# A change to a kernel

A Trainium2 kernel in raw Bass. Each change is traced through the code before it is run; then its result is given, and at the end why.

## The inputs

From the reference program:

~~~python
D_MODEL = 1024
BATCH = 1
SEQ = 512
DEPTH = 2
EPS = 1e-6
D_FF = 4 * D_MODEL
CONV_CH = D_MODEL // 2
CONV_WIDTH = 31
ATTN_HEAD_DIM = 64
ATTN_HEADS = (D_MODEL // 2) // ATTN_HEAD_DIM
ATTN_WIDTH = ATTN_HEADS * ATTN_HEAD_DIM
MOBA_BLOCK = 256
MOBA_TOP_K = 3
MOBA_Q_CHUNK = 32
AB_IN_WIDTH = 2 * CONV_CH + 3 * ATTN_WIDTH
AB_OUT_WIDTH = CONV_CH + ATTN_WIDTH
LRU_WIDTH = D_MODEL
LRU_HEADS = 8
LRU_BLOCK = LRU_WIDTH // LRU_HEADS
LRU_CONV_WIDTH = 4
LRU_C = 8.0
N_EVEN = (DEPTH + 1) // 2
N_ODD = DEPTH // 2
CHUNK = 64
N_META = 16
ROPE_THETA = 10000.0
A_HEADS = 4
A_DK = 128
A_DV = 128
A_CONV = 4
B_HEADS = 4
B_DH = 128
IDX_HEADS = 8
IDX_DIM = 64
TOPK_MAX = 256
TOPK_DIV = 4
Q_BLOCK = 64
D_FF_2 = 2816
FFN_CONV = 3
A_WIDTH = A_HEADS * A_DV
B_WIDTH = B_HEADS * B_DH
IN_SPLITS = (A_HEADS * A_DK, A_HEADS * A_DK, A_WIDTH, A_WIDTH, A_HEADS, A_HEADS,
             B_WIDTH, B_DH, B_DH, IDX_HEADS * IDX_DIM, IDX_DIM, IDX_HEADS)
IN_COLS = sum(IN_SPLITS)
def setup_inputs(seed=0):
    out = dict(first_inputs(seed))
    for name, value in second_inputs(seed + 1).items():
        if name != "x":
            out[name + "_2"] = value
    return out
def setup_inputs(seed=0):
    import zlib
    import numpy as np
    out = dict(_drawn_inputs(seed))
    spreads = {}
    factors = {'ab_ln_g': 3.021,
     'ab_ln_b': 5.101,
     'c_b_r': 8.0,
     'c_b_i': 8.0,
     'a_out_norm_2': 5.944,
     'q_norm_2': 8.0,
     'k_norm_2': 8.0,
     'kidx_norm_2': 5.868,
     'norm_ffn_2': 2.877}
    for name, (base, spread) in spreads.items():
        noise = np.random.default_rng([zlib.crc32(name.encode()), seed]).standard_normal(out[name].shape)
        drawn = base * np.exp(spread * noise) if base else spread * noise
        out[name] = __import__('jax').numpy.asarray(drawn.astype(out[name].dtype))
    for name, factor in factors.items():
        out[name] = (out[name] * factor).astype(out[name].dtype)
    return out
~~~

## The kernel

This version passes the check below. Parts that the changes do not touch are left out, as marked.

~~~python
import math
import concourse.bass as bass
from concourse import mybir
F32 = mybir.dt.float32
F32R = mybir.dt.float32r
ALU = mybir.AluOpType
ACT = mybir.ActivationFunctionType
AX = mybir.AxisListType
P = 128
D = 1024
KT = D // P
SEQ = 512
META = 16
T = SEQ + META
HALF = T // 2
# ... lines 16 to 18 left out
CONV_W = 31
HEADS = 8
DH = 64
# ... lines 22 to 69 left out
    for s, slot in enumerate(FILL):
# ... lines 71 to 77 left out
W_SLOTS = 4
# ... lines 79 to 86 left out
def feed_steps(stage):
    chunks, gated = chunks_of(stage), stage.startswith("layer")
    order = [("whole", 0, n) for n in range((2 if gated else 1) * whole_tiles(stage))]
# ... lines 90 to 97 left out
SUMS = ("s1", "s2", "s4", "s3")
LATER = 2
LOWS = 4
# ... lines 101 to 103 left out
    def column(name, layer, col, rows=range(KT)):
# ... lines 105 to 131 left out
        for half in range(2):
# ... lines 133 to 145 left out
        for kind, m in FILLERS:
# ... lines 147 to 167 left out
    for stage in STAGES:
# ... lines 169 to 171 left out
class Order:
    def __init__(self, plan, starts):
        self.ops, self.op_of, self.place = [], {}, []
        self.feeds, self.lag = {}, {}
        self.turned = []
        place, late, p = 0, 0, 0
        in_ring = [0] * (2 * W_SLOTS)
        def add(kind, piece, part, halves=1):
# ... lines 180 to 188 left out
        for stage, end in zip(STAGES, ends):
# ... lines 190 to 198 left out
            first, begin, kept, pair, pairs = p, len(self.ops), None, 0, []
            for what, e, n in steps:
# ... lines 201 to 212 left out
                else:
# ... lines 214 to 217 left out
                    if kept:
                        add(FACTORS[6], *kept)
                        kept = None
            whole = sum(what == "whole" for what, _, _ in steps)
            downs = 2 * sum(what == "down" for what, _, _ in steps)
            self.feeds[stage] = {"first": first, "whole": whole, "ops": range(begin + whole, len(self.ops)),
                                 "downs": downs, "pairs": pair, "pieces": pairs, "end": p}
            late += whole + downs - pieces
# ... lines 226 to 241 stand in the diff
        return n + ([0] + [late for first, late in self.lag.items() if first < n])[-1]
    def slot(self, p):
        return self.place[self.op_of[p]] // 2
    def half(self, o):
        return self.place[o] // 2, KT // 2 * P * (self.place[o] % 2)
    def parts_of(self, p):
        return [n for n, (kind, piece, _) in enumerate(self.ops)
                if (piece == p and kind in ("whole", "down", "a11", "a12")) or (piece == p - 1 and kind == "a22")]
PAD = 4
# ... lines 251 to 266 left out
class Counts:
# ... lines 268 to 270 left out
    def made(self, sem):
        self.seen[sem.name] = self.seen.get(sem.name, 0) + 1
        self.latest = (sem, self.seen[sem.name])
        return 1
    def mine(self):
        return self.latest
    def next(self, sem, n=1):
        self.seen[sem.name] = self.seen.get(sem.name, 0) + n
        return self.seen[sem.name]
# ... lines 280 to 283 left out
        self.nc, self.at, self.end = nc, start, end
    def take(self, name, shape, dtype=F32):
        size = 4 * math.prod(shape[1:])
        at = self.at
        self.at = at + -(-size // 32) * 32
# ... lines 289 to 291 left out
ROW_PAIRS, ROW_WIDE = 6, 32
# ... lines 293 to 303 left out
    out, at = {}, 0
# ... lines 305 to 312 left out
def build(nc, stream, xt, vec1, vec2, const1, const2, dist, lru_w, meta, saved_x, out):
    plan, starts = weight_plan()
    pieces = len(plan)
    order = Order(plan, starts)
# ... lines 317 to 324 left out
    wl = fixed.take("w_lo", [P, W_SLOTS, KT * P], F32R)
    scale = fixed.take("norm_scale", [P, T])
# ... lines 327 to 329 left out
    ub = ubp[:, :, PAD:]
# ... lines 331 to 340 left out
    def vec2_(layer, name, n=0, count=1):
# ... lines 342 to 353 left out
    th = mlp.take("token_sum_hi", [P, 4, KT // 2, HALF], F32R)
    place = mlp.at
    tl = mlp.take("token_sum_lo", [P, 4, KT // 2, HALF], F32R)
    tf = Area(nc, place, end).take("token_sum", [P, 4, KT // 2, HALF])
    weight_sum = mlp.take("weight_sum", [P, 3, KT // 2 * P])
    kept_product = mlp.take("kept_product", [P, 3, HALF])
    c8 = mlp.take("lru_rate", [P, 6, KT])
# ... lines 361 to 412 left out
    rest.at = W + 3 * TILES4 + 7 * 4 * A_HEADS * P
# ... lines 414 to 451 left out
        n, step = (SOLVED, 1) if u else (A_HEADS, P // SMALL)
# ... lines 453 to 465 left out
    w_hi, w_lo, w_used = sem("w_hi_ready"), sem("w_lo_ready"), sem("w_product_done")
    w_sum, product_kept, pair_out = sem("weight_sum_ready"), sem("product_kept"), sem("pair_out_of_psum")
    t_sum, t_ready = sem("token_sums_ready"), sem("token_sum_lo_ready")
    taken = sem("acc_taken")
    act_seq, dve_seq = sem("act_steps"), sem("dve_steps")
    sq_ready, sq_added, ss_full, root_ready = sem("square_ready"), sem("square_added"), sem("square_sum_full"), sem("root_ready")
    n_hi, n_ready = sem("n_or_token_sum_hi_ready"), sem("n_ready")
# ... lines 473 to 476 left out
    cent_ready, var_full, ln_root = sem("centred_then_lru_rate"), sem("variance_full"), sem("ln_root_then_lru_rate_exp")
# ... lines 478 to 495 left out
    abe_in, abe_out = sem("rates_in"), sem("rates_exp")
# ... lines 497 to 515 left out
    meta_landed = sem("meta_landed")
    uout_full = sem("unit_out_full")
    x_saved, gate_kept = sem("x_saved"), sem("first_gate_ready")
    meta_gained, both_sums, x_root = sem("meta_gained"), sem("ln_scaled_then_both_sums_ready"), sem("x_root_ready")
# ... lines 520 to 527 stand in the diff
        return a.rearrange("p (s t) -> p s t", s=2)
    def pieces_of(p):
        return len(plan[p][2])
# ... lines 531 to 548 left out
    def width_of(o):
        kind, p, _ = order.ops[o]
        return P * (pieces_of(p) if kind == "whole" else pieces_of(p) // 2)
    def weights_of(o):
        kind, p, part = order.ops[o]
        half = KT // 2 * P
# ... lines 555 to 558 left out
        if kind in ("a11", "a12"):
# ... lines 560 to 564 left out
    def halves_of(stage):
        if stage.startswith("mlp"):
            return [slice(META + SEQ // 2 * s, META + SEQ // 2 * (s + 1)) for s in range(2)]
        return [slice(HALF * s, HALF * (s + 1)) for s in range(2)]
# ... lines 569 to 572 left out
    def _(sp):
# ... lines 574 to 616 left out
        for p in range(RAW_SLOTS, pieces):
            q = p - RAW_SLOTS
            last = order.parts_of(q)[-1]
            if order.ops[last][0] == "down":
                sp.wait_ge(w_hi, last + 1)
# ... lines 622 to 631 left out
        for k in range(KT):
            sp.wait_ge(taken, evicted(pieces) - KT + k + 1)
            sp.dma_start(out[P * k:P * k + P, :], x[:, k, ROW]).then_inc(stored, 16)
# ... lines 635 to 658 stand in the diff
        at = {"piece": 0, "both": False, "block": 0, "evicted": 0}
        def product(job, hi, lo, cols, wait=None):
            p = at["piece"]
# ... lines 662 to 688 left out
        def both_square_sums():
# ... lines 690 to 692 left out
            pe.matmul(aux[:, 2, 0:HALF], ones, ub[:, 0, HALF:T], start=True, stop=True).then_inc(ss_full, 1)
# ... lines 694 to 722 left out
        def first_product():
            o = acc[:, bank_of(0), :]
            pe.wait_ge(w_hi, 1)
# ... lines 726 to 737 left out
        def mixer0():
# ... lines 739 to 756 left out
            def scores(n):
# ... lines 758 to 760 left out
                for hh in range(2):
                    half = slice(DH * hh, DH * hh + DH)
# ... lines 763 to 801 left out
            for n in range(ATTN_STEPS + 2):
# ... lines 803 to 827 left out
                if n == 15:
                    pe.wait_ge(ln_root, 1)
# ... lines 830 to 841 left out
        def mixer1():
# ... lines 843 to 860 left out
            first = at["piece"]
# ... lines 862 to 873 left out
        def pairs_and_downs(stage, cols):
            feed, parts = order.feeds[stage], halves_of(stage)
            width = parts[0].stop - parts[0].start
            hidden, sums, kept, out = c.at(h_ready), c.at(t_ready), c.at(product_kept), c.at(pair_out)
            done = evicted(feed["first"] + feed["whole"])
            low, high = slice(0, KT // 2), slice(KT // 2, KT)
            downs = [(e, 2 * n + part) for what, e, n in feed_steps(stage) if what == "down" for part in range(2)]
            tiles = [z for _, z in chunks_of(stage)]
            d = 0
            def banded(o, bank, hi, lo, opens):
                slot, at_ = order.half(o)
                for b in range(KT // 2):
                    for i, (w, v) in enumerate(((wh, hi), (wh, lo), (wl, hi))):
                        mm = pe.matmul(aux[:, bank, 0:width], w[:, slot, at_ + P * b:at_ + P * b + P], v[:, b, :],
                                       start=(opens and b == 0 and i == 0), stop=(b == KT // 2 - 1 and i == 2),
                                       skip_group_check=True)
                mm.then_inc(w_used, 1)
# ... lines 891 to 897 stand in the diff
                    if u >= 2:
                        pe.wait_ge(pair_out, out + 4 * (u - 1))
                    banded(o, X_BANK[u % 2], nh[:, low, parts[0]], nl[:, low, parts[0]], True)
                elif kind == "s1":
# ... lines 902 to 928 left out
                else:
                    e, m = downs[d]
                    slot, at_ = order.half(o)
# ... lines 932 to 936 left out
                    for b in range(n):
                        if m == 0:
                            pe.wait_ge(h_ready, hidden + tiles[e] - n + b + 1)
                        for i, (w, v) in enumerate(((wh, hid_hi), (wh, hid_lo), (wl, hid_hi))):
                            lhs = w[:, slot, at_ + P * b:at_ + P * b + P]
                            if cols == SEQ:
                                into = banks if wide_ else banks[:, 0, :]
# ... lines 944 to 1217 left out
        def slot(s):
# ... lines 1219 to 1320 left out
        for stage in STAGES:
# ... lines 1322 to 1330 left out
    def _(act):
        c = Counts()
        at = {"piece": 0, "split": 0, "squared": False, "high": 0}
        def split_one():
            o = at["split"]
            kind, p, u = order.ops[o]
            slot, at_ = order.half(o)
# ... lines 1338 to 1368 left out
        def high(k, gains, s):
# ... lines 1370 to 1439 left out
        def mixer0():
# ... lines 1441 to 1461 left out
            def copy_spread(pair):
                act.wait_ge(ri_full, c.next(ri_full))
                act.activation(qs[:, pair, :], acc[:, 1, :], ACT.Copy).then_inc(spread_copied, c.made(spread_copied))
            def y_high(tile, src):
                act.activation(y0_hi[tile], src, ACT.Copy).then_inc(y_hi, c.made(y_hi))
# ... lines 1467 to 1471 left out
            for n in range(ATTN_STEPS + 2):
# ... lines 1473 to 1496 left out
                if n == 12:
                    for i in range(4):
                        act.wait_ge(cent_ready, c.next(cent_ready))
                        act.activation(zpad[:, i, 0:SEQ], cv[:, i, :], ACT.Square).then_inc(vtok_ready, c.made(vtok_ready))
                if n == 13:
                    act.wait_ge(var_full, 1)
                    act.activation(rt[:, 0:SEQ], acc[:, 3, :], ACT.Sqrt, scale=1.0 / CONV_CH, bias=eps[:, 0:1])\
                        .then_inc(ln_root, c.made(ln_root))
# ... lines 1505 to 1507 left out
                if n == 16:
                    for i in range(4):
# ... lines 1510 to 1512 left out
                        act.wait_ge(*c.mine())
# ... lines 1514 to 1517 left out
        def mixer1():
# ... lines 1519 to 1541 left out
            def high_of(h):
                act.wait_ge(oz_ready, c.next(oz_ready))
                act.activation(y1_hi[h], xc[:, h, :], ACT.Copy).then_inc(y_hi, c.made(y_hi))
            job()
            job()
            act.wait_ge(cent_ready, 6)
            for h in range(KT):
                job()
                gates_of(h)
                if h == 3:
                    act.wait_ge(*c.mine())
# ... lines 1553 to 1577 left out
            high_of(5)
            job()
            gelu(7)
# ... lines 1581 to 1592 stand in the diff
            act.wait_ge(w_used, o + 1)
            if u:
                act.wait_ge(pair_out, c.at(pair_out) + 4 * (u - 1) + (1, 3, 2)[n])
            bank = Z_BANK if kind == "s1" else X_BANK[u % 2]
            act.activation(kept_product[:, n, 0:width], aux[:, bank, 0:width], ACT.Copy)\
                .then_inc(product_kept, c.made(product_kept))
        def mlp1(layer):
# ... lines 1600 to 1602 left out
            def hidden_high(tile):
                e = tile // 4
                act.wait_ge(h_sq, c.next(h_sq))
                act.activation(hid_hi[:, e % 2, tile - chunks[e][0], ROW], sb_[:, tile % 2, 0:SEQ], ACT.Copy)\
                    .then_inc(h_hi, c.made(h_hi))
# ... lines 1608 to 1620 stand in the diff
                split_before(o)
                if kind == "a11":
# ... lines 1623 to 1628 stand in the diff
                        hidden_high(feed["whole"] + 2 * pair + since // 2 - 1)
            c.next(pair_out, 4 * feed["pairs"])
            at["piece"] = feed["end"]
# ... lines 1632 to 1644 left out
        def last_downs_twice(feed):
            act.wait_ge(meta_gained, 2)
            act.activation(nh[:, :, 0:META], meta_n[:, :, :], ACT.Copy).then_inc(n_hi, c.made(n_hi))
# ... lines 1648 to 1653 left out
        def layer(l):
# ... lines 1655 to 1666 left out
            def square_of(t, into, after):
                if after:
                    act.wait_ge(dsq_used, summed + after)
                act.activation(into, t, ACT.Square).then_inc(dsq_ready, c.made(dsq_ready))
            def gain(t, name):
                act.activation(t, t, ACT.Copy, scale=vec(name)).then_inc(gained, c.made(gained))
# ... lines 1673 to 1698 left out
            act.activation(gt[:, 4, :], gt[:, 3, :], ACT.Exp, scale=-1.0).then_inc(act_seq, c.made(act_seq))
            act.activation(gt[:, 9, 0:4], vec("a_log_2", 0, 4), ACT.Exp).then_inc(act_seq, c.made(act_seq))
# ... lines 1701 to 1763 left out
            act.activation(vtok[:, 4, :], aux[:, 1, 0:P], ACT.Copy).then_inc(vtok_ready, c.made(vtok_ready))
# ... lines 1765 to 1768 left out
            act.activation(gt[:, 5, :], gt[:, 3, :], ACT.Exp).then_inc(act_seq, c.made(act_seq))
            act.activation(gt[:, 6, :], gt[:, 4, :], ACT.Exp).then_inc(abe_out, c.made(abe_out))
# ... lines 1771 to 1782 left out
            for h in range(4):
                act.activation(oh[:, 4 + h, :], ob[:, h, :], ACT.Copy).then_inc(o_hi, c.made(o_hi))
            for m in range(1, KEPT):
                job()
            for h in range(4):
                act.wait_ge(oz_ready, c.next(oz_ready))
                act.activation(oh[:, h, :], dq[:, h, :], ACT.Copy).then_inc(o_hi, c.made(o_hi))
            for m in range(4):
                second_gate(m)
            for m in range(KT):
                job()
                act.wait_ge(mix_ready, c.next(mix_ready))
                act.activation(yh[:, m, :], sqb[:, 0, :], ACT.Copy).then_inc(mix_hi, c.made(mix_hi))
# ... lines 1796 to 1806 left out
            def hidden_high(i):
                e, b = tile_at[i]
                act.wait_ge(h_sq, c.next(h_sq))
                act.activation(hid_hi[:, e % 2, b, kept], sb_[:, i % 2, kept], ACT.Copy).then_inc(h_hi, c.made(h_hi))
            whole = feed["whole"] // 2
# ... lines 1812 to 1822 stand in the diff
                if kind in ("a11", "s1", "s2"):
                    keep_product(o, u, HALF)
                if kind == "s1" and u:
                    hidden_high(whole + u - 1)
                if kind == "s3":
                    gate_silu(whole + u)
            hidden_high(whole + feed["pairs"] - 1)
# ... lines 1830 to 1849 left out
        def decays(u):
# ... lines 1851 to 1853 left out
            act.activation(egr[u % 2], by_head(aux[:, 3, :]), ACT.Exp).then_inc(egr_ready, c.made(egr_ready))
        def decay_steps(u):
            act.wait_ge(udt, c.next(udt))
            act.activation(dt[u % 2], dt[u % 2], ACT.Exp).then_inc(udt_exp, c.made(udt_exp))
        def send(u):
            act.wait_ge(unit_made, c.at(unit_made) + u + 1)
            for n, part in enumerate((M_PART, Q_PART)):
                act.dma_start(by_token(part, u), unit_out[:, u % 2, n, :, :]).then_inc(unit_sent[u % 2], 16)
# ... lines 1862 to 1866 left out
        def send_solved():
            act.wait_ge(blocks_solved, c.next(blocks_solved))
            act.dma_start(small_blocks(Y_PART, 0), turned[SOLVED:SOLVES, :, :]).then_inc(first_sent, 16)
            for part, t in ((X_PART, solved), (Y_PART, turned)):
                act.dma_start(small_blocks(part, 1), t[0:SOLVED, :, :]).then_inc(solved_sent, 16)
        def fetch_unit(u, parts=(M_PART, X_PART, Y_PART)):
            for part in parts:
                act.dma_start(mxy[:, u % 2, part, :, :], by_token(part, u)).then_inc(mxy_landed[u % 2], 16)
# ... lines 1875 to 1877 left out
        def slot(s, gate_tile):
# ... lines 1879 to 1883 left out
            def half(bank):
                act.wait_ge(up1_full, c.next(up1_full))
                act.activation(p1[:, :, :], by_head(bank), ACT.Copy).then_inc(up1_ready, c.made(up1_ready))
            def new_values(v):
                act.wait_ge(uv_full, c.next(uv_full))
                act.activation(vn[:, :, :], by_head(acc[:, 2 + v % 2, :]), ACT.Copy).then_inc(uv_ready, c.made(uv_ready))
# ... lines 1890 to 2002 left out
        for stage in STAGES:
# ... lines 2004 to 2012 left out
    def _(dve):
        c = Counts()
        at = {"piece": 0, "squared": False, "low": 0}
        def step(i):
            i.then_inc(dve_seq, c.made(dve_seq))
            return c.mine()
# ... lines 2019 to 2088 left out
        def mixer0():
# ... lines 2090 to 2092 left out
            for k in range(1, KT):
# ... lines 2094 to 2096 left out
                dve.tensor_tensor(ssq[:, ROW], ssq[:, ROW], first_squares[k], ALU.add).then_inc(sq_added, c.made(sq_added))
# ... lines 2098 to 2100 left out
            def convolve(n):
                for _ in range(n):
# ... lines 2103 to 2109 left out
                    into = held if j < CONV_W - 1 else cv[:, i, :]
# ... lines 2111 to 2118 left out
            for i in range(4):
# ... lines 2120 to 2122 left out
                dve.tensor_tensor(ub[:, i % 2, 0:SEQ], a, scale[:, ROW], ALU.mult).then_inc(taken, c.made(taken))
# ... lines 2124 to 2127 left out
                mine = c.mine()
                dve.wait_ge(sig_ready, i + 1)
                dve.wait_ge(*mine)
# ... lines 2131 to 2141 left out
            def shift(n, hh):
# ... lines 2143 to 2149 left out
                dve.tensor_tensor_reduce(sm[:, b, 0:w], aux[:, hh, 0:w], bias[:, hh, SEQ - w:SEQ], 1.0, 3e38,
                                         ALU.add, ALU.min, small[:, 0, b:b + 1]).then_inc(s_shift, c.made(s_shift))
# ... lines 2152 to 2167 left out
            for n in range(ATTN_STEPS):
# ... lines 2169 to 2181 left out
                if n == 12:
                    dve.wait_ge(gcol_full, c.next(gcol_full))
                    for i in range(4):
                        dve.scalar_tensor_tensor(cv[:, i, :], acc[:, 2, :], -1.0 / CONV_CH, cv[:, i, :], ALU.mult, ALU.add)\
                            .then_inc(cent_ready, c.made(cent_ready))
                if n == 14:
                    dve.wait_ge(ln_root, 1)
                    dve.wait_ge(*step(dve.reciprocal(ub[:, 0, 0:SEQ], rt[:, 0:SEQ])))
# ... lines 2190 to 2201 left out
        def add_to_x(cols=SEQ, back=0, norm_next=True, gains=None):
            s = ROW if cols == SEQ else slice(0, T)
            for m in range(KT):
# ... lines 2205 to 2209 left out
                xm = x[:, m, ROW] if cols == SEQ else wide(x[:, m, :])
                dve.tensor_tensor(xm, xm, a, ALU.add).then_inc(taken, c.made(taken))
                written[m] = c.mine()
                if norm_next and m:
                    add_square(m - 1, s)
                    if gains is not None:
# ... lines 2216 to 2243 stand in the diff
                a = full()
                dve.tensor_tensor(ub[:, h % 2, 0:SEQ], a, scale[:, ROW], ALU.mult).then_inc(taken, c.made(taken))
                for j in range(LRU_W):
                    w = vec("c_conv_w", LRU_W * h + j)
                    src = ubp[:, h % 2, PAD - LRU_W + 1 + j:PAD - LRU_W + 1 + j + SEQ]
                    dve.wait_ge(*c.mine())
# ... lines 2250 to 2254 left out
            def gated(h):
                dve.wait_ge(ri_sig, h + 1)
                dve.tensor_tensor(xc[:, h, :], xc[:, h, :], sb_[:, h % 2, 0:SEQ], ALU.mult)\
                    .then_inc(xc_gated, c.made(xc_gated))
# ... lines 2259 to 2320 left out
            mixed(6)
            low(5)
            mixed(7)
# ... lines 2324 to 2357 stand in the diff
            feed = order.feeds[stage]
            if u >= feed["pairs"]:
                return
            p, n, half = feed["pieces"][u], SUMS.index(name), KT // 2 * P
            a11, a12 = raw[:, p % RAW_SLOTS, 0:half], raw[:, p % RAW_SLOTS, half:2 * half]
            a21, a22 = raw[:, (p + 1) % RAW_SLOTS, 0:half], raw[:, (p + 1) % RAW_SLOTS, half:2 * half]
            if name == "s1":
                for q in (p, p + 1):
                    dve.wait_ge(landed[q % RAW_SLOTS], 16 * (q // RAW_SLOTS + 1))
            if u:
                dve.wait_ge(w_lo, order.low[order.index[name, feed["pieces"][u - 1], u - 1]])
            if name in ("s2", "s4"):
                dve.wait_ge(*at["sum"])
            s1, s2, s4, s3 = (sum_tiles[k] for k in SUMS)
            if name == "s1":
                i = dve.tensor_tensor(s1, a21, a22, ALU.add)
            elif name == "s2":
                i = dve.tensor_tensor(s2, s1, a11, ALU.subtract)
            elif name == "s4":
                i = dve.tensor_tensor(s4, a12, s2, ALU.subtract)
            else:
                i = dve.tensor_tensor(s3, a21, a11, ALU.subtract)
            i.then_inc(w_sum, c.made(w_sum))
            at["sum"] = c.mine()
        def pair_product(o, into, bank, kept, width):
            dve.wait_ge(w_used, o + 1)
            dve.wait_ge(product_kept, c.at(product_kept) + 3 * order.ops[o][2] + (1, 2, 3)[kept])
            dve.tensor_tensor(into, aux[:, bank, 0:width], kept_product[:, kept, 0:width], ALU.add)\
                .then_inc(pair_out, c.made(pair_out))
        def down(o, d, stage, cols):
# ... lines 2388 to 2397 left out
            dve.tensor_tensor(xm, xm, a, ALU.add).then_inc(taken, c.made(taken))
            written[m] = c.mine()
        def last_downs(stage, cols, gains=None, twice=False):
# ... lines 2401 to 2412 left out
        def mlp1(layer):
            stage = f"mlp{layer}"
            feed, chunks = order.feeds[stage], chunks_of(stage)
            first, second = halves_of(stage)
            width = SEQ // 2
            def gains(k):
                return vec("mlp_norm", 8 * layer + k)
            norm(gains, SEQ)
            waiting = []
            def low():
# ... lines 2423 to 2426 left out
                dve.tensor_tensor(hid_lo[:, e % 2, b, ROW], sb_[:, tile % 2, 0:SEQ], hid_hi[:, e % 2, b, ROW].bitcast(F32),
                                  ALU.subtract).then_inc(h_ready, c.made(h_ready))
            def squared(tile):
                u = ub[:, tile % 2, 0:SEQ]
                dve.tensor_tensor(sb_[:, tile % 2, 0:SEQ], u, u, ALU.mult).then_inc(h_sq, c.made(h_sq))
                waiting.append(tile)
            def whole(tile):
                a = full()
                dve.scalar_tensor_tensor(ub[:, tile % 2, 0:SEQ], a, 0.0, scale[:, ROW], ALU.max, ALU.mult)\
                    .then_inc(taken, c.made(taken))
                if waiting:
                    low()
# ... lines 2439 to 2463 stand in the diff
                if kind == "a12":
                    pair, since = u, 0
                    pair_product(o, ub[:, 0, 0:width], Y_BANK, 0, width)
                elif kind == "s4":
                    pair_product(o, ub[:, 0, width:SEQ], Z_BANK, 2, width)
                    dve.wait_ge(*c.mine())
# ... lines 2470 to 2476 left out
                elif kind == "a22":
# ... lines 2478 to 2480 left out
                    lower = c.mine()
                    dve.wait_ge(*half_out)
                    upper = step(dve.scalar_tensor_tensor(ub[:, 1, width:SEQ], ub[:, 1, width:SEQ], 0.0, scale[:, second],
                                                          ALU.max, ALU.mult))
                    weight_sum_of(stage, u + 1, "s3")
# ... lines 2486 to 2491 stand in the diff
                    if since == 1:
                        weight_sum_of(stage, pair + 1, "s2")
                    elif since == 2:
                        weight_sum_of(stage, pair + 1, "s4")
                        low()
                    elif since == 4:
# ... lines 2498 to 2505 left out
        def layer(l):
# ... lines 2507 to 2512 left out
            wscale = wide(scale[:, :])
# ... lines 2514 to 2518 left out
            dve.tensor_tensor(wide(ik[0:64, :]), a[0:64], wide(scale[0:64, :]), ALU.mult).then_inc(taken, c.made(taken))
            def whole_tile(t):
                a = full()
                dve.tensor_tensor(wide(t), a, wscale, ALU.mult).then_inc(taken, c.made(taken))
# ... lines 2523 to 2526 left out
            def rates():
# ... lines 2528 to 2530 left out
                dve.wait_ge(*step(dve.tensor_tensor(by_unit(2), abt[:, :, 8:12], all_units(vec("dt_bias_2", 0, 4)), ALU.add)))
                dve.wait_ge(*step(dve.tensor_scalar(gt[:, 3, :], gt[:, 2, :], -1.0, None, ALU.mult)))
                dve.tensor_tensor(gt[:, 3, :], gt[:, 3, :], gt[:, 2, :], ALU.max).then_inc(abe_in, c.made(abe_in))
            def decay_logs():
                dve.wait_ge(abe_out, c.next(abe_out))
                log1p(gt[:, 4, :], (gt[:, 5, :], gt[:, 6, :], gt[:, 7, :]), gt[:, 8, :])
                dve.wait_ge(*step(dve.scalar_tensor_tensor(gt[:, 2, :], gt[:, 2, :], 0.0, gt[:, 8, :], ALU.max, ALU.add)))
# ... lines 2538 to 2555 left out
            def delta_in(n):
                a = full()
                dve.tensor_tensor(wide(ub[:, n % 2, :]), a, wscale, ALU.mult).then_inc(taken, c.made(taken))
            def delta_taps(n):
# ... lines 2560 to 2562 left out
                for j in range(1, 4):
                    w = vec("conv_a_2", 4 * tile + j)
                    src = ubp[:, n % 2, PAD - 3 + j:PAD - 3 + j + T]
                    if j > 1:
                        dve.wait_ge(*c.mine())
                    s = silu_in if j == 3 else dve_seq
                    dve.scalar_tensor_tensor(t, src, w, t, ALU.mult, ALU.add).then_inc(s, c.made(s))
# ... lines 2570 to 2581 left out
            def gate_tile(m):
                a = full()
                dve.tensor_tensor(wide(x[:, m, :]), a, wscale, ALU.mult).then_inc(taken, c.made(taken))
            def decay_sums():
                dve.wait_ge(gcol_full, c.next(gcol_full))
                dve.wait_ge(*step(dve.tensor_copy(gt[:, 3, :], aux[:, 3, 0:20])))
                dve.tensor_tensor(gt[:, 4, :], aux[:, 3, 32:52], gt[:, 3, :], ALU.subtract).then_inc(g_in, c.made(g_in))
# ... lines 2589 to 2694 left out
            def kept_gate(m):
                a = full()
                dve.tensor_tensor(wide(gates[m]), a, wscale, ALU.mult).then_inc(taken, c.made(taken))
# ... lines 2698 to 2703 left out
            dve.wait_ge(*c.mine())
# ... lines 2705 to 2715 left out
            for m in range(KT):
# ... lines 2717 to 2726 left out
                dve.wait_ge(*c.mine())
# ... lines 2728 to 2736 left out
            def gains(k):
                return vec("norm_ffn_2", k)
            norm(gains, T)
            waiting = []
            def low():
# ... lines 2742 to 2744 left out
                dve.tensor_tensor(hid_lo[:, e % 2, b, kept], sb_[:, i % 2, kept], hid_hi[:, e % 2, b, kept].bitcast(F32),
                                  ALU.subtract).then_inc(h_ready, c.made(h_ready))
            def convolve(i, latest):
                b = i % 2
                for j in range(3):
# ... lines 2750 to 2754 left out
                    else:
                        s = silu_in if j == 2 else dve_seq
                        dve.scalar_tensor_tensor(sb_[:, b, :], src, w, sb_[:, b, :], ALU.mult, ALU.add)\
                            .then_inc(s, c.made(s))
                        latest = c.mine()
            def gated(i, up, latest):
                b = i % 2
                dve.wait_ge(csig, c.next(csig))
# ... lines 2763 to 2793 stand in the diff
                kind, p, u = order.ops[o]
                i = feed["whole"] // 2 + u if kind in FACTORS else None
                if kind == "a12":
                    pair, since = u, 0
                    pair_product(o, ub[:, i % 2, 0:HALF], Y_BANK, 0, HALF)
                    if waiting:
                        low()
                elif kind == "s4":
                    pair_product(o, ub[:, i % 2, HALF:T], Z_BANK, 2, HALF)
                    dve.wait_ge(*c.mine())
# ... lines 2804 to 2849 left out
        def first_selection():
            step(dve.memset(selb[:, 0:META], 0.0))
            dve.wait_ge(*step(dve.tensor_copy(selb[:, META:SEL_AT[1]], const("ahead"))))
        def selection(latest):
# ... lines 2854 to 2859 left out
            dve.wait_ge(*c.mine())
# ... lines 2861 to 2887 left out
        def solve_start(l):
            flat = solved[0:SOLVES].rearrange("p r c -> p (r c)")
            step(dve.memset(flat, 0.0))
            dve.wait_ge(*c.mine())
            step(dve.memset(flat[:, ::SMALL + 1], 1.0))
            dve.wait_ge(blocks_landed, 32 * (l + 1))
        def solve_rows(a, z):
            for j in range(a, z):
# ... lines 2896 to 2899 left out
                dve.wait_ge(*c.mine())
# ... lines 2901 to 2904 left out
        def solve_end(l):
            dve.wait_ge(*c.mine())
# ... lines 2907 to 2929 left out
        def slot(s, filler):
# ... lines 2931 to 3052 left out
        for stage in STAGES:
# ... lines 3054 to 3068 left out
def tables2(np):
    f32 = np.float32
    p, i = np.arange(P)[:, None], np.arange(P)[None, :]
    parts = {}
    for name, dim in (("a", P), ("i", 64)):
        half = dim // 2
# ... lines 3075 to 3077 left out
        low = (i % dim) < half
# ... lines 3079 to 3085 left out
    parts["rows"] = np.tile((n // ROW_WIDE == n % ROW_WIDE)[None, :], (P, 1))
    parts["row_factor"] = np.tile(np.where(p % ROW_WIDE < 4, 1.0, 1.0 / P), (1, 8))
    parts["is_meta"] = np.tile(p < META, (1, 8))
# ... lines 3089 to 3091 left out
def kernel(**inputs):
# ... lines 3093 to 3112 left out
    plan, _ = weight_plan()
    stream = np.stack([piece(*p) for p in plan])
# ... lines 3115 to 3148 left out
~~~

## The check

Each version is built for the chip and then run in the instruction-level simulator with its race detector on. The run must end, and the outputs must be finite and agree with the reference within bounds. A version can fail by a data race, a semaphore race, a deadlock, NaN or inf, wrong values, a read of memory that it has not written, or a refusal by the build. The simulator fills memory that was never written with NaN and refuses most reads of bytes that still belong to an earlier tile.

## Change 1, to the kernel above

~~~diff
--- before.py
+++ after.py
@@ -226,16 +226,21 @@
             self.lag[first + whole] = late
         self.op_of[p] = len(self.ops)
         self.index = {op: n for n, op in enumerate(self.ops)}
-        self.low, self.sent, low, sent = [], [], 0, 0
-        for kind, _, _ in self.ops:
-            low, sent = low + (kind != "down"), sent + (kind == "down")
+        self.low, self.sent, low, sent = [], {}, 0, [0] * LOWS
+        for o, (kind, _, part) in enumerate(self.ops):
+            low += kind != "down"
             self.low.append(low)
-            self.sent.append(sent)
+            if kind == "down" and part == 0:
+                n = len(self.sent) // 2 % LOWS
+                before, sent[n] = sent[n], sent[n] + 16 * len(self.transfers(o))
+                self.sent[o] = self.sent[o + 1] = (n, before, sent[n])
         self.sums, sums = {}, 0
         for feed in self.feeds.values():
             for q in feed["pieces"]:
                 sums += len(SUMS)
                 self.sums[q] = sums
+    def transfers(self, o):
+        return [(o, 2)] if self.place[o] + 1 < 2 * W_SLOTS else [(o, 1), (o + 1, 1)]
     def used(self, n):
         return self.op_of[n]
     def evicted(self, n):
@@ -520,8 +525,8 @@
     gate_sent = sem("gate_sent")
     gate_back = [sem(f"gate_back_{n}") for n in range(4)]
     low_of = [sem(f"down_low_landed_{n}") for n in range(LOWS)]
-    def low_landed(d):
-        return low_of[d % LOWS], 16 * (d // LOWS + 1)
+    def low_landed(o):
+        return low_of[order.sent[o][0]], order.sent[o][2]
     def first(u):
         return META + P * (u - 1) if u else 0
     def wide(a):
@@ -635,24 +640,42 @@
         sp.wait_ge(stored, 16 * KT)
     @block.gpsimd
     def _(pool):
-        for o, (kind, p, part) in enumerate(order.ops):
+        def send(first):
+            n, before, _ = order.sent[first]
+            if before:
+                pool.wait_ge(low_of[n], before)
+            for o, halves in order.transfers(first):
+                _, p, part = order.ops[o]
+                slot, at = order.half(o)
+                w = width_of(o)
+                pool.wait_ge(w_hi, o + halves)
+                into = wl[:, slot, at:at + w]
+                if halves == 2:
+                    into = wl[:, :, :].rearrange("p s c -> p (s c)").rearrange("p (h c) -> p h c", c=KT // 2 * P)[
+                        :, order.place[o]:order.place[o] + 2, 0:w]
+                    source = stream[p, :, 0:2 * w].rearrange("p (h c) -> p h c", h=2)
+                else:
+                    source = stream[p, :, part * w:part * w + w]
+                pool.dma_start(into, source, accum_op=ALU.add).then_inc(low_of[n], 16)
+        def subtract(o):
             slot, at = order.half(o)
             n = width_of(o)
             source = weights_of(o)
-            if kind == "down":
-                d = order.sent[o] - 1
-                if d >= LOWS:
-                    pool.wait_ge(*low_landed(d - LOWS))
-                pool.wait_ge(w_hi, o + 1)
-                pool.dma_start(wl[:, slot, at:at + n], stream[p, :, part * n:part * n + n], accum_op=ALU.add)\
-                    .then_inc(low_landed(d)[0], 16)
-                continue
             pool.wait_ge(w_hi, o + 1)
             for a in range(0, n, 2 * P):
                 z = min(a + 2 * P, n)
                 i = pool.tensor_tensor(wl[:, slot, at + a:at + z], source[:, a:z],
                                        wh[:, slot, at + a:at + z].bitcast(F32), ALU.subtract)
             i.then_inc(w_lo, 1)
+        for o, (kind, _, part) in enumerate(order.ops):
+            ahead = o + 1 < len(order.ops) and order.ops[o + 1][0] == "down"
+            if kind == "s3" and ahead:
+                send(o + 1)
+            if kind == "down":
+                if part == 0 and order.ops[o - 1][0] != "s3":
+                    send(o)
+            else:
+                subtract(o)
     @block.tensor
     def _(pe):
         c = Counts()
@@ -891,7 +914,7 @@
             for o in feed["ops"]:
                 kind, p, u = order.ops[o]
                 if kind == "down":
-                    pe.wait_ge(*low_landed(order.sent[o] - 1))
+                    pe.wait_ge(*low_landed(o))
                 else:
                     pe.wait_ge(w_lo, order.low[o])
                 if kind == "a11":
@@ -1581,12 +1604,10 @@
             high_of(6)
             high_of(7)
             last_jobs(SEQ, STAGES[-1] != "mix1", lambda k: vec("mlp_norm", 8 + k))
-        def token_sums_high(stage):
-            parts = halves_of(stage)
-            width = parts[0].stop - parts[0].start
-            for n in range(4):
-                act.wait_ge(t_sum, c.next(t_sum))
-                act.activation(th[:, n, :, 0:width], tf[:, n, :, 0:width], ACT.Copy).then_inc(n_hi, c.made(n_hi))
+        def token_sum_high(stage, n):
+            width = halves_of(stage)[0].stop - halves_of(stage)[0].start
+            act.wait_ge(t_sum, c.next(t_sum))
+            act.activation(th[:, n, :, 0:width], tf[:, n, :, 0:width], ACT.Copy).then_inc(n_hi, c.made(n_hi))
         def keep_product(o, u, width):
             kind = order.ops[o][0]
             n = ("a11", "s1", "s2").index(kind)
@@ -1608,13 +1629,9 @@
             for i in range(feed["whole"]):
                 split_before(used(at["piece"]))
                 at["piece"] += 1
-                if i == 1:
-                    token_sums_high(stage)
                 hidden_high(i)
-            if layer == 0:
-                act.wait_ge(cent_ready, 5)
-                act.activation(c8[:, 1, :], c8[:, 0, :], ACT.Exp, scale=-1.0)\
-                    .then_inc(ln_root, c.made(ln_root))
+                for n in ((0,), (1,), (2, 3))[i] if i < 3 else ():
+                    token_sum_high(stage, n)
             since = 0
             for o in feed["ops"][:-KT]:
                 kind, p, u = order.ops[o]
@@ -1623,6 +1640,10 @@
                     pair, since = u, 0
                 if kind in ("a11", "s1", "s2"):
                     keep_product(o, u, SEQ // 2)
+                if layer == 0 and kind == "s4" and u == 3:
+                    act.wait_ge(cent_ready, 5)
+                    act.activation(c8[:, 1, :], c8[:, 0, :], ACT.Exp, scale=-1.0)\
+                        .then_inc(ln_root, c.made(ln_root))
                 if kind == "down":
                     since += 1
                     if since in (2, 4):
@@ -1812,11 +1833,16 @@
             for i in range(whole):
                 split_before(used(at["piece"]))
                 gate_silu(i)
-                if i == 1:
-                    token_sums_high(stage)
+                if i == 0:
+                    token_sum_high(stage, 0)
                 split_before(used(at["piece"] + 1))
                 at["piece"] += 2
                 hidden_high(i)
+                if i == 0:
+                    token_sum_high(stage, 1)
+                elif i == 1:
+                    token_sum_high(stage, 2)
+                    token_sum_high(stage, 3)
             for o in feed["ops"][:-KT]:
                 kind, p, u = order.ops[o]
                 split_before(o)
@@ -2216,28 +2242,47 @@
                         norm_low(m - 1, gains(m - 1), s)
             at["squared"] = norm_next
             at["low"] = KT - 1 if norm_next and gains is not None else 0
-        def log1p(e, tmp, sum_):
+        def log1p_begin(e, tmp, sum_):
             d, s, s2 = tmp
             dve.wait_ge(*step(dve.tensor_scalar(d, e, 2.0, None, ALU.add)))
             dve.wait_ge(*step(dve.reciprocal(d, d)))
             dve.wait_ge(*step(dve.tensor_tensor(s, e, d, ALU.mult)))
             dve.wait_ge(*step(dve.tensor_tensor(s2, s, s, ALU.mult)))
             dve.wait_ge(*step(dve.tensor_scalar(sum_, s2, 1.0 / 17.0, None, ALU.mult)))
-            for n in (15, 13, 11, 9, 7, 5, 3):
-                dve.wait_ge(*step(dve.scalar_tensor_tensor(sum_, sum_, 1.0 / n, s2, ALU.add, ALU.mult)))
-            dve.wait_ge(*step(dve.scalar_tensor_tensor(sum_, sum_, 1.0, s, ALU.add, ALU.mult)))
+        def log1p_terms(tmp, sum_, terms):
+            for n in terms:
+                dve.wait_ge(*step(dve.scalar_tensor_tensor(sum_, sum_, 1.0 / n, tmp[2], ALU.add, ALU.mult)))
+        def log1p_end(tmp, sum_):
+            dve.wait_ge(*step(dve.scalar_tensor_tensor(sum_, sum_, 1.0, tmp[1], ALU.add, ALU.mult)))
             dve.wait_ge(*step(dve.tensor_scalar(sum_, sum_, 2.0, None, ALU.mult)))
-        def lru_rates():
+        def log1p(e, tmp, sum_):
+            log1p_begin(e, tmp, sum_)
+            log1p_terms(tmp, sum_, (15, 13, 11, 9, 7, 5, 3))
+            log1p_end(tmp, sum_)
+        RATE_PARTS = (c8[:, 3, :], c8[:, 4, :], c8[:, 5, :])
+        def rates_in():
             lam = v1[:, V1["c_lambda"][0]:V1["c_lambda"][1]]
             dve.wait_ge(*step(dve.tensor_scalar(c8[:, 2, :], lam, -1.0, 0.0, ALU.mult, ALU.max)))
             dve.wait_ge(*step(dve.tensor_scalar(c8[:, 0, :], lam, -1.0, None, ALU.mult)))
             dve.tensor_tensor(c8[:, 0, :], c8[:, 0, :], lam, ALU.max).then_inc(cent_ready, c.made(cent_ready))
-            dve.wait_ge(ln_root, 2)
-            log1p(c8[:, 1, :], (c8[:, 3, :], c8[:, 4, :], c8[:, 5, :]), c8[:, 0, :])
+        def rates_out():
             dve.wait_ge(*step(dve.tensor_tensor(c8[:, 2, :], c8[:, 2, :], c8[:, 0, :], ALU.add)))
             dve.wait_ge(*step(dve.tensor_scalar(c8[:, 2, :], c8[:, 2, :], 8.0, None, ALU.mult)))
             step(dve.tensor_scalar(c8[:, 4, :], c8[:, 2, :], -2.0, None, ALU.mult))
             dve.tensor_scalar(c8[:, 3, :], c8[:, 2, :], -1.0, None, ALU.mult).then_inc(cent_ready, c.made(cent_ready))
+        def lru_rates(u):
+            if u == 2:
+                rates_in()
+            elif u == 4:
+                dve.wait_ge(ln_root, 2)
+                log1p_begin(c8[:, 1, :], RATE_PARTS, c8[:, 0, :])
+            elif u == 6:
+                log1p_terms(RATE_PARTS, c8[:, 0, :], (15, 13, 11, 9))
+            elif u == 8:
+                log1p_terms(RATE_PARTS, c8[:, 0, :], (7, 5, 3))
+            elif u == 10:
+                log1p_end(RATE_PARTS, c8[:, 0, :])
+                rates_out()
         def mixer1():
             norm(lambda k: vec("mix_norm", 8 + k), SEQ)
             def convolved(h):
@@ -2324,34 +2369,33 @@
             low(6)
             low(7)
             add_to_x(norm_next=STAGES[-1] != "mix1", gains=lambda k: vec("mlp_norm", 8 + k))
-        def token_sums(stage, gains):
+        def token_sum(stage, gains, n):
             first, second = halves_of(stage)
             width = first.stop - first.start
             low, high = range(KT // 2), range(KT // 2, KT)
-            t1, t2, t3, t4 = ([tf[:, n, k, 0:width] for k in low] for n in range(4))
+            t = [tf[:, n, k, 0:width] for k in low]
             def ended(k, i):
                 ready = t_sum if k == KT // 2 - 1 else dve_seq
                 i.then_inc(ready, c.made(ready))
                 return c.mine()
-            difference = [step(dve.tensor_tensor(t1[k], x[:, k, second], x[:, k, first], ALU.subtract)) for k in low]
-            made = []
+            if n == 0:
+                difference = [step(dve.tensor_tensor(t[k], x[:, k, second], x[:, k, first], ALU.subtract)) for k in low]
+                for k in low:
+                    dve.wait_ge(*difference[k])
+                    at["sum"] = ended(k, dve.tensor_scalar(t[k], t[k], gains(k), None, ALU.mult))
+                return
+            if n < 3:
+                dve.wait_ge(*at["sum"])
+            tiles, part = ((high, second), (low, first), (high, first))[n - 1]
             for k in low:
-                dve.wait_ge(*difference[k])
-                made.append(ended(k, dve.tensor_scalar(t1[k], t1[k], gains(k), None, ALU.mult)))
-            made2 = []
-            for k in low:
-                dve.wait_ge(*made[k])
-                made2.append(ended(k, dve.scalar_tensor_tensor(t2[k], x[:, high[k], second], gains(high[k]), t1[k],
-                                                               ALU.mult, ALU.subtract)))
-            for k in low:
-                dve.wait_ge(*made2[k])
-                ended(k, dve.scalar_tensor_tensor(t3[k], x[:, k, first], gains(k), t2[k], ALU.mult, ALU.subtract))
-            for k in low:
-                ended(k, dve.scalar_tensor_tensor(t4[k], x[:, high[k], first], gains(high[k]), t2[k],
-                                                  ALU.mult, ALU.subtract))
+                i = dve.scalar_tensor_tensor(t[k], x[:, tiles[k], part], gains(tiles[k]), tf[:, min(n - 1, 1), k, 0:width],
+                                             ALU.mult, ALU.subtract)
+                at["sum"] = ended(k, i)
         def token_sum_low(stage, n):
             width = halves_of(stage)[0].stop - halves_of(stage)[0].start
             dve.wait_ge(n_hi, c.next(n_hi))
+            if n < 2:
+                dve.wait_ge(*at["sum"])
             dve.tensor_tensor(tl[:, n, :, 0:width], tf[:, n, :, 0:width], th[:, n, :, 0:width].bitcast(F32), ALU.subtract)\
                 .then_inc(t_ready, c.made(t_ready))
         def weight_sum_of(stage, u, name):
@@ -2439,25 +2483,26 @@
                 dve.wait_ge(taken, c.at(taken))
                 squared(tile)
             whole(0)
-            token_sums(stage, gains)
+            token_sum(stage, gains, 0)
             whole(1)
+            token_sum(stage, gains, 1)
             token_sum_low(stage, 0)
             whole(2)
+            token_sum(stage, gains, 2)
+            token_sum(stage, gains, 3)
+            whole(3)
             token_sum_low(stage, 1)
             weight_sum_of(stage, 0, "s1")
             weight_sum_of(stage, 0, "s2")
-            whole(3)
+            whole(4)
             token_sum_low(stage, 2)
             weight_sum_of(stage, 0, "s4")
+            whole(5)
             token_sum_low(stage, 3)
-            whole(4)
             weight_sum_of(stage, 0, "s3")
-            whole(5)
             low()
             if layer:
                 two_norms_ahead()
-            else:
-                lru_rates()
             d = since = 0
             for o in feed["ops"][:-KT]:
                 kind, p, u = order.ops[o]
@@ -2486,6 +2531,8 @@
                     dve.wait_ge(*lower)
                     dve.wait_ge(*upper)
                     squared(feed["whole"] + 2 * u + 1)
+                    if layer == 0:
+                        lru_rates(u)
                 elif kind == "down":
                     down(o, d, stage, SEQ)
                     d, since = d + 1, since + 1
@@ -2763,31 +2810,37 @@
                 dve.wait_ge(*latest)
                 dve.tensor_tensor(sb_[:, b, kept], sqb[:, b, kept], up[:, kept], ALU.mult).then_inc(h_sq, c.made(h_sq))
                 waiting.append(i)
-            def whole(i):
-                b = i % 2
+            def whole_gate(i):
                 a = full()
-                dve.tensor_tensor(wide(ub[:, b, :]), a, wscale, ALU.mult).then_inc(taken, c.made(taken))
+                dve.tensor_tensor(wide(ub[:, i % 2, :]), a, wscale, ALU.mult).then_inc(taken, c.made(taken))
                 mine = c.mine()
                 if waiting:
                     low()
                 convolve(i, mine)
-                conv = c.mine()
+                return c.mine()
+            def whole_up(i, conv):
                 a = full()
                 dve.wait_ge(*conv)
-                dve.tensor_tensor(wide(ub[:, b, :]), a, wscale, ALU.mult).then_inc(taken, c.made(taken))
-                gated(i, ub[:, b, :], c.mine())
-            whole(0)
-            token_sums(stage, gains)
-            whole(1)
+                dve.tensor_tensor(wide(ub[:, i % 2, :]), a, wscale, ALU.mult).then_inc(taken, c.made(taken))
+                gated(i, ub[:, i % 2, :], c.mine())
+            conv = whole_gate(0)
+            token_sum(stage, gains, 0)
+            whole_up(0, conv)
+            token_sum(stage, gains, 1)
+            conv = whole_gate(1)
+            token_sum(stage, gains, 2)
+            token_sum(stage, gains, 3)
+            whole_up(1, conv)
             token_sum_low(stage, 0)
             weight_sum_of(stage, 0, "s1")
+            conv = whole_gate(2)
             token_sum_low(stage, 1)
             weight_sum_of(stage, 0, "s2")
-            whole(2)
+            whole_up(2, conv)
+            weight_sum_of(stage, 0, "s4")
             token_sum_low(stage, 2)
-            weight_sum_of(stage, 0, "s4")
+            weight_sum_of(stage, 0, "s3")
             token_sum_low(stage, 3)
-            weight_sum_of(stage, 0, "s3")
             low()
             d = 0
             for o in feed["ops"][:-KT]:
~~~

### Trace

1. Hunks in order.
 - `Order`: `sent` becomes a dict with one tuple per pair of downs, holding (semaphore, before, after). `transfers(o)` is new.
 - `low_landed(o)` is keyed by op.
 - Pool queue: `send` issues one DMA over two ring halves, or two DMAs at the wrap. It is called before the subtraction of `s3` when a down follows.
 - PE: the down wait uses `low_landed(o)`.
 - ACT: `token_sum_high` is spread over the whole tiles. The rate Exp moves to op `s4`, u == 3.
 - DVE: `log1p` is split, `lru_rates(u)` is spread over pairs 2 to 10, `token_sum` runs one n at a time, and `whole` is divided into gate and up.
 - Buffers touched: `wl`, `tf`/`tl`/`th`, `c8`. Semaphores touched include `low_of`, `w_hi`, `w_lo`, `t_sum`, `n_hi`, `cent_ready`, `ln_root`.

2. Down counts by hand. First pair: `n = len(self.sent) // 2 % LOWS` = 0, before 0, after 16, or 32 when two transfers are needed. The fifth pair returns to n = 0 with before = 16 or 32, and `pool.wait_ge(low_of[n], before)` stands before its first DMA. Could two DMAs on one semaphore let a partial count pass? Each posts 16, and both PE and Pool wait only for the group total, so a mixture of partial completions cannot reach it. The increments of the next group are issued only after the previous total was seen. This closes.

3. Addresses. `wl` is 4 × 1024 = 8 × 512 columns, and the view splits it with c = 512. For place 0..6 the slice `place:place + 2` holds both halves. At place 7, `place + 1 < 8` is false, so (o,1) and (o+1,1) each use `order.half`. The source `stream[p, :, 0:2w]` viewed as (2, w) puts part 0 at 0..w and part 1 at w..2w, the same as `part * w`. Partitions remain dim 0 on both sides. Accumulating DMAs belong to the Pool queue by the Trainium skill's DMA page, and these are issued there. The joint transfer waits for `w_hi >= o + 2`, so both high parts, and what ACT left in `wl`, precede it.

4. Can the early `send` lock up? At `s3` = op o, Pool waits for `w_hi` up to o + 3 before giving `w_lo` for o. ACT must therefore split o + 1 and o + 2 without the product of o. A ring of 8 halves makes the former occupant of o + 2's place op o − 6 or earlier (a whole takes two halves), and PE needs only earlier lows for that. ACT's printed work at `s3` is `gate_silu(whole + u)` in the layer stage. Its gate halves come from `a12` and `s4`, both before `s3`. In the mlp stage nothing waits at `s3`, and `hidden_high` at since == 2 comes after the second down's split; its tile comes from `a12`/`s4`. The body of `split_before` is left out. No printed dependency runs back to the low of `s3`.

5. Raw slots: a down's DMA reads `stream` in DRAM, so SP's release on `w_hi` alone still suffices. In the mlp stage the DVE wait on `w_lo` for the previous pair's `s3` sits in `weight_sum_of(..., u + 1, "s3")`, under `a22`, after the downs that follow `s3`. By then Pool has passed `subtract`. No cycle.

6. Is each down sent exactly once? After `s3` with a down next: `send(o + 1)`, and then part 0 sees `ops[o - 1]` equal to `s3` and skips. Otherwise part 0 sends, and part 1 never does. Every case is covered.

7. Token sums. `tf` and `tl` start at the same `place`, so each low overwrites its own sum. Sum 1 reads `tf[0]`, and sums 2 and 3 read `tf[1]` (min(1,1) = 1, min(2,1) = 1). In the mlp stage low 0 follows sum 1, and low 1 follows sums 2 and 3. In the layer stage both lows follow all four sums. Signs and tiles: n = 1 is high/second minus t1, n = 2 low/first minus t2, n = 3 high/first minus t2. These equal the removed formulas.

8. The per-k waits `made[k]` are gone. Does `dve.wait_ge(*at["sum"])` cover k = 0..2? It names the increment of k = 3, the last instruction, and the vector queue is strict FIFO by the Trainium skill's PSUM page. The kernel already relies on this form: only the last k raises `t_sum`, yet ACT reads all four, and `c8[:, 4, :]` is published by the `cent_ready` increment of the following instruction. Sum 3 needs no new wait, because sum 2 waited for sum 1.

9. `at["sum"]` is shared with weight sums. Mlp: low 1 comes before weight sum `s1`, so it waits on sum 3. Between `s2` and `s4` only `token_sum_low(2)` intervenes, which neither sets nor uses it. Layer: low 0 waits on sum 3; low 1 then waits on weight `s1`, later in the same queue, so nothing is lost. Weight `s2` still finds `s1`, and `s4` finds `s2`.

10. ACT against DVE, mlp. ACT emits highs 0 / 1 / 2,3 after `hidden_high(0)`, `(1)`, `(2)`. DVE low 0 needs only high 0, and low 1 after `whole(3)` needs high 1. Low 2 after `whole(4)` and low 3 after `whole(5)` need the third trip. `hidden_high(2)` needs `whole(2)`, which precedes sums 2 and 3. If ACT splits `s1` (op 8) up to three ops ahead, it does so on trip i = 5. The DVE sum for it needs ACT only through trip 2 or so. No circular wait appears.

11. Layer: `gate_silu(0)` needs `whole_gate(0)`. High 0 needs sum 0, issued before `whole_up(0)`. High 1 follows `hidden_high(0)`, and sum 1 follows `whole_up(0)`. Highs 2 and 3 follow `hidden_high(1)`. `conv` is returned and awaited before `ub` is overwritten, as before. Four `t_sum`, `n_hi` and `t_ready` increments each are kept.

12. `th[:, 0]` is written earlier by ACT. Could PE still be reading an old occupant? `t_sum` follows `full()` of the stage's first whole tile, behind all earlier PE work. Closed.

13. LRU rates: D_FF gives 32 tiles, 6 are whole, so there are 13 pairs, u 0..12; triggers 2, 4, 6, 8, 10 all occur. `cent_ready` is 4 from mixer 0 and becomes 5 at `a22` of pair 2. ACT waits for it at `s4` of pair 3 and raises `ln_root` to 2. DVE waits for that in pair 4. `a22(2)` precedes `s4(3)`. `c8[:, 0]` is rewritten only after the Exp. The terms 15..3 are all applied, and `cent_ready` 6 arrives in pair 10, before mixer 1.

14. Forecast: no fault follows from the printed lines. The riskiest new access is the two-half accumulate issued ahead of `s3`. It is closed by `pool.wait_ge(w_hi, o + halves)` and by PE's wait for the group total. Residual doubt lies in the unprinted lookahead of `split_before`. A pass is expected.

Verdict before the run: it passes the check (chance of passing: 84 in 100).

### Result

The version passed the check. It also gave the right result on a Trainium2 chip.

## Why change 1 passed

A near version failed with a data race:

~~~text
RaceCondition: Single-core race (core 0)
WRITE(token_sum_lo_71) without proper synchronization with prior op READ(token_sum_72) which is DVE instruction #296, but this WRITE is only synchronized with DVE instructions through #293.
[cut]
~~~

From that version to this one:

~~~diff
--- before.py
+++ after.py
@@ -2395,4 +2395,6 @@
             width = halves_of(stage)[0].stop - halves_of(stage)[0].start
             dve.wait_ge(n_hi, c.next(n_hi))
+            if n < 2:
+                dve.wait_ge(*at["sum"])
             dve.tensor_tensor(tl[:, n, :, 0:width], tf[:, n, :, 0:width], th[:, n, :, 0:width].bitcast(F32), ALU.subtract)\
                 .then_inc(t_ready, c.made(t_ready))
~~~

The easiest break is the storage that `tl` and `tf` share: both start at `place`, so `tl[:, n]` overwrites `tf[:, n]`. Sum 1 reads `tf[:, 0]`, and sums 2 and 3 read `tf[:, 1]`. In `mlp1`, `token_sum(stage, gains, 1)` now stands directly before `token_sum_low(stage, 0)`. The `n_hi` wait only shows that ACT has copied sum 0; it says nothing about the DVE reads by sum 1. `if n < 2: dve.wait_ge(*at["sum"])` closes this. `at["sum"]` then names sum 1's last increment, at k = 3.

The near version lacked only that wait. Its message names a write of `token_sum_lo_71` after a read of `token_sum_72`, DVE #296, with DVE order known only through #293. The pair is likely low 0 against sum 1's first reader: after the `taken` instruction of `whole(1)`, the `low` and `squared` instructions come before the four of sum 1, which matches a gap of three.

In the old order `token_sum_low(stage, 0)` came after `whole(1)`, whose `dve.wait_ge(taken, c.at(taken))` stood after all the sums.

The rule here is that a DVE write through one tensor over bytes that an earlier DVE instruction read through another (`tl` over `tf`) needs a wait covering that read, or an explicit drain; it comes from the message and the code. What the missing wait would do on the chip is not run.

The trace in hindsight. The forecast was right. Step 7 found the shared storage, and step 8 explained why the k = 3 increment covers a group, but only for the reads between sums. The deciding pair, mlp low 0 against sum 1, was never closed: step 9 takes up low 1 in mlp and lows 0 and 1 in the layer, but not this pair.

Step 9 is false in "only `token_sum_low(2)` intervenes": `whole(4)` stands between `s2` and `s4` too. It sets no `at["sum"]` in its printed lines.

Steps 4 and 5 rest on the left-out operation order, and step 4 also on `split_before`. Step 4's "or earlier (a whole takes two halves)" points the wrong way: a whole within the last eight halves would make the former occupant a later op than o − 6. Step 10 guesses with "op 8" and "through trip 2 or so". Step 12 rests on the left-out `full`. The passing run settles the doubt about a deadlock from ACT's lookahead for this program.

To carry over. When a change brings a reader of a shared-storage tile right before the same engine's overwrite, check that the overwrite has a wait covering that read, such as one for the reader's last increment, or an explicit drain, and not only a wait for another engine's copy.
